# A change to a kernel

A Trainium2 kernel in raw Bass. Each change is traced through the code before it is run; then its result is given, and at the end why.

## The inputs

From the reference program:

~~~python
D_MODEL = 1024
BATCH = 1
SEQ = 512
DEPTH = 2
CHUNK = 64
N_EVEN = (DEPTH + 1) // 2
N_ODD = DEPTH // 2
D_MIX = D_MODEL
D_A = D_MIX // 2
A_HEADS = 8
A_HEAD_DIM = D_A // A_HEADS
A_CONV = 4
LRU_C = 8.0
D_B = D_MIX // 2
B_GROUPS = 8
B_GROUP_DIM = D_B // B_GROUPS
SGU_BLOCK = 128
N_HEADS = 16
HEAD_DIM = D_MODEL // N_HEADS
N_PREV_CHUNKS = 8
BAND = (N_PREV_CHUNKS + 1) * CHUNK
MAX_REL = 256
N_REL = 2 * MAX_REL + 1
D_FF = 2752
FFN_CONV = 3
EPS = 1e-6
NEG_INF = -1e30
kernel_name = "hybrid_rglru_sgu_bandattn_convffn"
~~~

The reference program's inputs, by name, type and shape:

~~~text
x: float32 [1, 512, 1024]
norm_ab: float32 [1, 1024]
w_in_ab: float32 [1, 1024, 2048]
lru_conv_w: float32 [1, 4, 512]
lru_conv_b: float32 [1, 512]
lru_gate_r_w: float32 [1, 8, 64, 64]
lru_gate_r_b: float32 [1, 512]
lru_gate_i_w: float32 [1, 8, 64, 64]
lru_gate_i_b: float32 [1, 512]
lru_lambda: float32 [1, 512]
sgu_ln_g: float32 [1, 512]
sgu_ln_b: float32 [1, 512]
sgu_w: float32 [1, 8, 128, 128]
sgu_b: float32 [1, 8, 128]
w_out_ab: float32 [1, 1024, 1024]
norm_attn: float32 [1, 1024]
w_qkv: float32 [1, 1024, 3072]
rel_bias: float32 [1, 16, 513]
w_o: float32 [1, 1024, 1024]
norm_ffn: float32 [2, 1024]
ffn_w_up: float32 [2, 1024, 5504]
ffn_conv_w: float32 [2, 3, 5504]
ffn_conv_b: float32 [2, 5504]
ffn_w_down: float32 [2, 2752, 1024]
norm_final: float32 [1024]
~~~

## The kernel

This version passes the check below. Parts that the changes do not touch are left out, as marked.

~~~python
from contextlib import ExitStack
import numpy as np
import concourse.bass as bass
from concourse import mybir
F32 = mybir.dt.float32
F32R = mybir.dt.float32r
ACT = mybir.ActivationFunctionType
ALU = mybir.AluOpType
P = 128
D = 1024
T = 512
KT = D // P
# ... lines 13 to 16 left out
D_A = 512
MT_A = D_A // P
# ... lines 19 to 25 left out
MASKED = 1e30
RAW = 6
RING = 3
UNIT = KT * P
FIRST = UNIT // 2
WARM_UP = 14
ROW = 2048
FIRST_TILES = [(unit, k) for unit in range(2) for k in range(KT)]
STAT_AT = 4
U_AX, U_BU = 0, 9
U_BV, U_GATES = [4, 5, 7, 8], 6
U_AG, U_SGU = [13, 14, 16, 17], 15
U_OUT = 18
U_UP = [U_OUT + KT, 0]
U_DOWN = [U_UP[0] + 2 * FF_PAIRS + 1, 0]
U_QKV = U_DOWN[0] + 3 * KT
U_WO = U_QKV + 3 * PAIRS
U_UP[1] = U_WO + KT
U_DOWN[1] = U_UP[1] + 2 * FF_PAIRS + 1
UNITS = U_DOWN[1] + 3 * KT
DOWN_KT = [8, 8, FF_KT - 16]
N_NORMS = 5
C_GAIN = 0
HALF = T // 2
OUT_POOL = 3
C_FFN = C_GAIN + N_NORMS * KT
FFN_COLS = FF_KT * 8
C_LRU = C_FFN + 2 * FFN_COLS
N_PARAMS = C_LRU + MT_A * 8
EXT = T + P
EXT_CLIP = T - MAX_REL - 1
STAT_BANK = 7
# ... lines 58 to 63 stand in the diff
SGU_BANKS = [4, 6, 7]
OUT_AHEAD = 2
UP_BANKS = [0, 1, 2, 5, 6, 7]
CONV_BANKS = [3, 4]
ATT_PROJ_BANKS = [0, 1]
SCORE_BANKS = [[2, 3], [4, 5], [6, 7]]
V_TAIL = 4
V_TAIL_FIRST = 6
FINAL_BANKS = [4, 5]
FINAL_STAT_BANKS = [7, 6]
V_BANK = 7
AV_BANKS = [2, 7]
RES_BANKS = [[6, 2] + [3, 4] * 3, [3, 4] * 4, [0, 1] + [3, 4] * 3, [3, 4] * 4]
Y_ORDER = [4, 5, 6, 7, 0, 1, 2, 3]
SCORE_GROUPS = [[(3, 0)], [(2, 0), (0, 384)], [(1, 0)]]
SCORE_STEPS = [(hh, i) for hh in range(2) for group in SCORE_GROUPS for i, _ in group]
P_OFF = [0, 128, 384, 768]
P_COLS = 1280
TR_GROUPS = [[(hh, i, j) for i, j in blocks] for hh in range(2)
             for blocks in ([(0, 0), (1, 0), (2, 0), (3, 0)], [(1, 1), (2, 1), (3, 1), (3, 3)])]
TR_GROUPS.append([(hh, i, 2) for hh in range(2) for i in (2, 3)])
TR_BANKS = [2, 4, 3, 5, 6]
TR_EACH = 1 + len(TR_GROUPS)
KEY_OFF = [0, 512, 1024, 896]
class Steps:
    def __init__(self, sem):
        self.sem, self.n, self.turn, self.per = sem, 0, None, 0
    def enter(self, turn, per):
        self.turn, self.per, self.at = turn, per, self.n
    def leave(self, turns):
        assert self.n - self.at == self.per, (self.n - self.at, self.per)
        self.n, self.turn = self.at + turns * self.per, None
    def value(self):
        return self.n if self.turn is None else self.turn * self.per + self.n
def trunk(nc, x_in, weights, params, rel_rev, ln_g, ln_b, sgu_b, out):
    ctx = ExitStack()
    with ctx:
        def persistent(name, shape, dt):
            return ctx.enter_context(nc.sbuf_tensor(name, shape, dt))
        def sem(name):
            return ctx.enter_context(nc.semaphore(name))
# ... lines 105 to 120 left out
        lru_rate = small[:, 18:22]
        ln_mv = small[:, 22:30].rearrange("p (n c) -> p n c", c=2)
        ln_var = small[:, 30:34]
        ln_rstd = small[:, 34:38]
        ln_tmp = small[:, 38:42]
# ... lines 126 to 131 left out
        lru_rate2 = small[:, 62:66]
# ... lines 133 to 136 left out
        with ExitStack() as phase:
# ... lines 138 to 144 left out
            mxh = mixer("mxh", [P, MT_A, T], F32R)
            mxl = mixer("mxl", [P, MT_A, T], F32R)
            axc = mixer("axc", [P, MT_A, T], F32)
            rec = mixer("rec", [P, MT_A, T], F32)
            vg = mixer("vg", [P, MT_A, T], F32)
            gu = mixer("gu", [P, T], F32)
            lng = mixer("lng", [P, D_A], F32)
            lnb = mixer("lnb", [P, D_A], F32)
# ... lines 153 to 172 left out
            kh = att_mem("kh", [P, T], F32R)
            kl = att_mem("kl", [P, T], F32R)
            vv = att_mem("vv", [P, 4, 2, P], F32R)
            pth = att_mem("pth", [P, 2, P_COLS], F32R)
            ptl = att_mem("ptl", [P, 2, P_COLS], F32R)
            p_sb = att_mem("p_sb", [P, 2, P_COLS], F32)
            q_sb = att_mem("q_sb", [P, T], F32)
            k_sb = att_mem("k_sb", [P, T], F32)
            v_sb = att_mem("v_sb", [P, T], F32)
            o_sb = att_mem("o_sb", [P, T], F32)
            bias = att_mem("bias", [P, 2, 2, T], F32)
        bank = [ctx.enter_context(nc.psum_tensor(f"bank{i}", [P, T], F32)) for i in range(8)]
        ext_d = nc.dram_tensor("ext_scratch", (HEADS, EXT), F32).ap()
        bias_d = nc.dram_tensor("bias_scratch", (HEADS, P, T), F32).ap()
        raw_in = [sem(f"raw_in{i}") for i in range(RAW)]
        x_in_sem = [sem(f"x_in{i}") for i in range(KT)]
        half_in = [sem(f"half_in{i}") for i in range(2)]
        half_hi, half_lo, warm_ready, lru_in = (sem(n) for n in ("half_hi", "half_lo", "warm_ready", "lru_in"))
        gains_in, rate_done = sem("gains_in"), sem("rate_done")
        par_in, rel_in, ext_out, bias_out = sem("par_in"), sem("rel_in"), sem("ext_out"), sem("bias_out")
        mask_out, ln_in, out_done = sem("mask_out"), sem("ln_in"), sem("out_done")
        bias_in = [sem(f"bias_in{i}") for i in range(2)]
        w_hi, w_lo, w_used = sem("w_hi"), sem("w_lo"), sem("w_used")
        x_ready, x_hi, x_lo, x_sq, x_acc = (sem(n) for n in ("x_ready", "x_hi", "x_lo", "x_sq", "x_acc"))
        stat_mm, root_done, col_done, spread_mm, rstd_done = (
            sem(n) for n in ("stat_mm", "root_done", "col_done", "spread_mm", "rstd_done"))
        dve_step, pool_step = sem("dve_step"), sem("pool_step")
        const_done, ident_done, maskt_done, ext_done = (
            sem(n) for n in ("const_done", "ident_done", "maskt_done", "ext_done"))
        lam_abs, lam_exp, ax_scaled, ax_tap, ax_conv, ax_hi, ax_lo = (
            sem(n) for n in ("lam_abs", "lam_exp", "ax_scaled", "ax_tap", "ax_conv", "ax_hi", "ax_lo"))
# ... lines 204 to 211 stand in the diff
        up_free, conv_done, silu_done, prod_done, act_hi, act_lo = (
            [sem(f"{n}{layer}") for layer in range(2)]
            for n in ("up_free", "conv_done", "silu_done", "prod_done", "act_hi", "act_lo"))
        qkv_out, qk_hi, qk_lo, score_mm, score_out, exp_done, p_norm = (
            sem(n) for n in ("qkv_out", "qk_hi", "qk_lo", "score_mm", "score_out", "exp_done", "p_norm"))
        ptr_mm, ptr_hi, ptr_lo, av_mm, o_half, o_sum, o_hi, o_lo, rsum_inv = (
            sem(n) for n in ("ptr_mm", "ptr_hi", "ptr_lo", "av_mm", "o_half", "o_sum", "o_hi", "o_lo", "rsum_inv"))
        final_mm, x_last, final_sq, out_dve, out_pool = (
            sem(n) for n in ("final_mm", "x_last", "final_sq", "out_dve", "out_pool"))
        def gain(norm, m):
            return par[:, bass.ds(m + (C_GAIN + norm * KT), 1)] if not isinstance(m, int) \
                else par[:, C_GAIN + norm * KT + m:C_GAIN + norm * KT + m + 1]
        def lru_par(m, k):
            return par[:, C_LRU + 8 * m + k:C_LRU + 8 * m + k + 1]
        def tile_of(buf, m):
            return buf[:, m] if isinstance(m, int) else buf[:, bass.ds(m, 1), :]
        def proj_bank(c, turn, which):
            if (c, turn, which) == (0, 0, 2):
                return V_BANK
            return ATT_PROJ_BANKS[(c + which) % 2]
        def score_bank(c, turn, g, hh):
            if (c, turn, g, hh) == (0, 0, 2, 1):
                return ATT_PROJ_BANKS[0]
            return SCORE_BANKS[g][hh]
        def transposed(buf, t):
            if t == TR_EACH - 1:
                return buf[:, :, 1024:1280]
            return buf[:, (t - 1) // 2, 512 * ((t - 1) % 2):512 * ((t - 1) % 2) + 512]
        def transposed_bank(t):
            src = bank[V_BANK if t == 0 else TR_BANKS[t - 1]][:]
            return src.rearrange("p (h n) -> p h n", h=2) if t == TR_EACH - 1 else src
        block = ctx.enter_context(nc.Block())
        @block.sync
        def _(sp):
# ... lines 246 to 270 left out
            sp.dma_start(lnb[:], bass.AP(ln_b.tensor, 0, [[0, P], [1, D_A]])).then_inc(ln_in, 16)
# ... lines 272 to 300 left out
        def _(pool):
            steps = Steps(pool_step)
            def link(ins):
                ins.then_inc(pool_step, 1)
                steps.n += 1
                pool.wait_ge(pool_step, steps.value())
            def split_lo(c, turn=0):
                pool.wait_ge(w_hi, c + 1 + RAW * turn)
                low, high = (w[:, c % RING].rearrange("p k c -> p (k c)") for w in (wl, wh))
                nc.gpsimd.tensor_tensor(low[:, 0:FIRST], raw[:, c % RAW, 0:FIRST], high[:, 0:FIRST], ALU.subtract)
                nc.gpsimd.tensor_tensor(low[:, FIRST:], raw[:, c % RAW, FIRST:], high[:, FIRST:],
                                        ALU.subtract).then_inc(w_lo, 1)
# ... lines 313 to 315 left out
            link(nc.gpsimd.memset(ident[:], 0.0))
            nc.gpsimd.affine_select(out=ident[:], in_=ident[:], compare_op=ALU.not_equal, fill=1.0, base=0,
                                    pattern=[[-1, P]], channel_multiplier=1).then_inc(ident_done, 1)
            for c in range(2):
                low, high = (w[:, c].rearrange("p k c -> p (k c)") for w in (wl, wh))
                pool.wait_ge(half_hi, c + 1)
                nc.gpsimd.tensor_tensor(low[:, 0:FIRST], raw[:, c, 0:FIRST], high[:, 0:FIRST], ALU.subtract
                                        ).then_inc(half_lo, 1)
                pool.wait_ge(w_hi, c + 1)
                nc.gpsimd.tensor_tensor(low[:, FIRST:], raw[:, c, FIRST:], high[:, FIRST:], ALU.subtract
                                        ).then_inc(w_lo, 1)
            def conv_lo(m):
                pool.wait_ge(ax_hi, m + 1)
                nc.gpsimd.tensor_tensor(mxl[:, m], axc[:, m], mxh[:, m], ALU.subtract).then_inc(ax_lo, 1)
            def v_split_lo(n):
                pool.wait_ge(v_hi, n + 1)
                nc.gpsimd.tensor_tensor(mxl[:, n], vg[:, n], mxh[:, n], ALU.subtract).then_inc(v_lo, 1)
            def y_split_lo(s):
                y = Y_ORDER[s]
                pool.wait_ge(y_hi, s + 1)
                nc.gpsimd.tensor_tensor(yl[:, y], (rec if y < MT_A else vg)[:, y % MT_A], yh[:, y],
                                        ALU.subtract).then_inc(y_lo, 1)
            split_lo(2)
            nc.gpsimd.memset(maskt[:], MASKED).then_inc(maskt_done, 1)
            for c in range(3, 6):
                split_lo(c)
            conv_lo(0)
            split_lo(6)
            for m in range(1, MT_A):
                conv_lo(m)
            for c in range(7, 13):
                split_lo(c)
            v_split_lo(0)
            split_lo(13)
            v_split_lo(1)
            pool.wait_ge(raw_in[U_SGU % RAW], 16 * (U_SGU // RAW + 1))
            pool.wait_ge(w_lo, 14)
            pool.wait_ge(v_lo, 2)
            nc.gpsimd.memset(raw[CHUNK:P, U_SGU % RAW].rearrange("p (g i) -> p g i", g=GROUPS)[:, :, 0:CHUNK],
# ... lines 355 to 362 stand in the diff
            y_split_lo(1)
            split_lo(17)
            y_split_lo(2)
            y_split_lo(3)
            split_lo(18)
            y_split_lo(4)
            y_split_lo(5)
            split_lo(19)
            y_split_lo(6)
            y_split_lo(7)
            split_lo(20)
            assert U_OUT == 3 * RAW
            for c in range(U_OUT + 3, 4 * RAW):
                split_lo(c)
            with pool.Fori(1, UNITS // RAW - 3) as turn:
                for c in range(3 * RAW, 4 * RAW):
                    split_lo(c, turn)
            pool.wait_ge(x_hi, 5 * KT - 1)
            for half in range(2):
                pool.wait_ge(rstd_done, 5 + half)
                cols = slice(HALF * half, HALF * half + HALF)
                for m in range(OUT_POOL):
                    nc.gpsimd.tensor_tensor(x[:, m, cols], x[:, m, cols], rstd[:, cols], ALU.mult).then_inc(out_pool, 1)
        @block.scalar
        def _(act):
            def split_hi(c, turn=0):
                if c >= UNITS:
                    return
                act.wait_ge(raw_in[c % RAW], 16 * (c // RAW + 1) + 16 * turn)
                if c == U_SGU:
                    act.wait_ge(sgu_masked, 1)
                if c >= RING:
                    act.wait_ge(w_used, c - (RING - 1) + RAW * turn)
                nc.scalar.activation(wh[:, c % RING].rearrange("p k c -> p (k c)"), raw[:, c % RAW],
                                     ACT.Copy).then_inc(w_hi, 1)
            def norm_hi(norm, m):
                nc.scalar.activation(tile_of(xh, m), tile_of(x, m), ACT.Copy, scale=gain(norm, m)).then_inc(x_hi, 1)
            def square_free(norm, m):
                act.wait_ge(x_acc, norm * KT + m - 1)
            def norm_square(norm, m, even):
                xm = tile_of(x, m)
                nc.scalar.activation(tile_of(sq, even) if isinstance(m, int) else sq[:, even:even + 1, :],
                                     xm, ACT.Square).then_inc(x_sq, 1)
            def norm_tile(norm, m, even):
                xm = tile_of(x, m)
                square_free(norm, m)
                if norm < 4:
                    norm_hi(norm, m)
                norm_square(norm, m, even)
                if norm == 4:
                    nc.scalar.activation(xm, xm, ACT.Copy, scale=gain(norm, m)).then_inc(x_hi, 1)
            def statistics(norm):
                act.wait_ge(stat_mm, norm + 1)
                nc.scalar.activation(root, bank[STAT_BANK][:, 0:4], ACT.Sqrt, bias=eps).then_inc(root_done, 1)
                act.wait_ge(spread_mm, norm + 1)
                nc.scalar.activation(rstd[:], bank[STAT_BANK][:], ACT.Copy).then_inc(rstd_done, 1)
            def preload(func, at=None):
                nc.scalar.activation(idle2 if at is None else idle_mix[:, at:at + 1], idle, func)
            def half_hi_part(c):
                act.wait_ge(half_in[c], 16)
                nc.scalar.activation(wh[:, c].rearrange("p k c -> p (k c)")[:, 0:FIRST], raw[:, c, 0:FIRST],
                                     ACT.Copy).then_inc(half_hi, 1)
            def other_half_hi(c):
                act.wait_ge(raw_in[c], 16)
                nc.scalar.activation(wh[:, c].rearrange("p k c -> p (k c)")[:, FIRST:], raw[:, c, FIRST:],
                                     ACT.Copy).then_inc(w_hi, 1)
            def first_hi(m):
                act.wait_ge(x_in_sem[m], 16)
                norm_hi(0, m)
# ... lines 432 to 449 stand in the diff
                dst = bank[SQUARE_BANKS[(m - 1) % 4]] if m else acc
                nc.scalar.activation(dst[:], x[:, m], ACT.Square).then_inc(x_sq, 1)
            split_hi(3)
            split_hi(4)
            statistics(0)
            def conv_tap(m):
                act.wait_ge(ax_scaled, m + 1)
                nc.scalar.activation(bank[MIX_BANKS[m]][:], axp[:, m % 2, 3:3 + T], ACT.Identity,
                                     scale=lru_par(m, 3), bias=lru_par(m, 4)).then_inc(ax_tap, 1)
            def conv_hi(m):
                act.wait_ge(ax_conv, m + 1)
                nc.scalar.activation(mxh[:, m], axc[:, m], ACT.Copy).then_inc(ax_hi, 1)
            conv_tap(0)
            conv_tap(1)
            split_hi(5)
            conv_hi(0)
            conv_tap(2)
            conv_hi(1)
            conv_tap(3)
            split_hi(6)
            conv_hi(2)
            conv_hi(3)
            split_hi(7)
            def sigmoids(m):
                for g in range(2):
                    item = 2 * m + g
                    if item < 2 * MT_A - 1:
                        act.wait_ge(gates_mm, item + 1)
                    else:
                        act.wait_ge(w_used, U_GATES + 1)
                    ps = bank[MIX_BANKS[item % 4]][:]
                    nc.scalar.activation(ps if g else rec[:, m], ps, ACT.Sigmoid,
                                         bias=lru_par(m, 5 + g)).then_inc(gate_sig, 1)
            def tanh_rate(m):
                act.wait_ge(gate_sig, 2 * m + 1)
                nc.scalar.activation(expm[:, m], rec[:, m], ACT.Tanh, scale=lru_rate[:, m:m + 1]).then_inc(tanh_done, 1)
# ... lines 486 to 492 stand in the diff
            sigmoids(2)
            sigmoids(3)
            tanh_rate(2)
            tanh_rate(3)
            for m in range(MT_A):
                if m >= 2:
                    act.wait_ge(ix_done, m + 1)
                nc.scalar.activation(bank[DECAY_BANKS[m]][:], rec[:, m], ACT.Exp, scale=lru_rate2[:, m:m + 1]
                                     ).then_inc(decay2_done, 1)
            split_hi(9)
            for m in range(MT_A):
                nc.scalar.activation(decay[:, m], rec[:, m], ACT.Exp, scale=lru_rate[:, m:m + 1]).then_inc(decay_done, 1)
            split_hi(10)
            preload(ACT.Gelu_apprx_tanh, 3)
            for n in range(4):
                if n < 3:
                    act.wait_ge(bv_mm, n + 1)
                else:
                    act.wait_ge(w_used, U_BV[3] + 1)
                ps = bank[BV_BANKS[n]][:]
                nc.scalar.activation(ps, ps, ACT.Gelu_apprx_tanh, scale=rstd_col[:, n:n + 1]).then_inc(gelu_v, 1)
            split_hi(11)
            preload(ACT.Sqrt, 4)
            act.wait_ge(ln_var_done, 1)
            nc.scalar.activation(ln_rstd, ln_var, ACT.Sqrt).then_inc(ln_root, 1)
            for m in range(MT_A):
                if m == 0:
                    act.wait_ge(expm_done, MT_A)
                if m >= 2:
                    act.wait_ge(u_done, m - 1)
                nc.scalar.activation(bank[ROOT_BANKS[m % 2]][:], expm[:, m], ACT.Sqrt, scale=-1.0).then_inc(expm_root, 1)
# ... lines 524 to 530 stand in the diff
                nc.scalar.activation(ps if m < MT_A - 1 else gu[:], ps, ACT.Gelu_apprx_tanh).then_inc(gelu_u, 1)
            def gelu_gate(m):
                act.wait_ge(ag_scaled, m + 1)
                ps = bank[AG_BANKS[m]][:]
                nc.scalar.activation(ps, ps, ACT.Gelu_apprx_tanh).then_inc(gelu_g, 1)
            def split_y(s):
                act.wait_ge(y_prod, s + 1)
                src = rec if Y_ORDER[s] < MT_A else vg
                nc.scalar.activation(yh[:, Y_ORDER[s]], src[:, Y_ORDER[s] % MT_A], ACT.Copy).then_inc(y_hi, 1)
            v_split_hi(0)
            v_split_hi(1)
            split_hi(13)
            v_split_hi(2)
            v_split_hi(3)
            preload(ACT.Gelu_apprx_tanh, 5)
            gelu_up(0)
            gelu_up(1)
            split_hi(14)
            gelu_up(2)
            split_hi(U_SGU)
            gelu_up(3)
            gelu_gate(0)
            split_hi(16)
            split_y(0)
            split_y(1)
            split_hi(17)
            for s in range(2, 5):
                split_y(s)
            gelu_gate(1)
            split_hi(18)
            split_y(5)
            gelu_gate(2)
# ... lines 563 to 573 left out
            def ffn(layer):
                preload(ACT.Silu)
                base = U_UP[layer]
                def gate_up(j, turn):
# ... lines 578 to 582 left out
                    nc.scalar.activation(tile_of(ah, j + 3 * turn),
                                         bank[CONV_BANKS[1]][:].rearrange("p (a t) -> p a t", a=1),
                                         ACT.Copy).then_inc(act_hi[layer], 1)
# ... lines 586 to 592 left out
                nc.scalar.activation(ah[0:FF_TAIL, FF_PAIRS], cu[0:FF_TAIL], ACT.Copy).then_inc(act_hi[layer], 1)
# ... lines 594 to 609 left out
            preload(ACT.Exp)
# ... lines 611 to 617 left out
            def split_qk(c, turn, which):
                act.wait_ge(qkv_out, 3 * c + which + 1 + 6 * turn)
                nc.scalar.activation((kh if which else qh)[:], (k_sb if which else q_sb)[:],
                                     ACT.Copy).then_inc(qk_hi, 1)
            def exponentials(c, turn):
                for s, (hh, i) in enumerate(SCORE_STEPS):
                    act.wait_ge(score_out, 8 * c + s + 1 + 16 * turn)
                    blk = p_sb[:, hh, P_OFF[i]:P_OFF[i] + P * (i + 1)]
                    nc.scalar.activation(blk, blk, ACT.Exp, scale=-1.0, bias=neg_min[:, 4 * hh + i:4 * hh + i + 1],
                                         accum_out=psums[:, 4 * hh + i:4 * hh + i + 1]).then_inc(exp_done, 1)
            def split_transposed(c, turn, t):
# ... lines 629 to 631 left out
                if t == 0:
                    nc.scalar.activation(vv[:, :, :, 0:HD], transposed_bank(t).rearrange("p (j h d) -> p j h d", j=4, h=2),
                                         ACT.Copy).then_inc(ptr_hi, 1)
                    return
                nc.scalar.activation(transposed(pth, t), transposed_bank(t), ACT.Copy).then_inc(ptr_hi, 1)
            def half_o(c, turn, hh):
# ... lines 638 to 641 left out
                nc.scalar.activation(o_sb[half], bank[AV_BANKS[hh]][other, :], ACT.Copy).then_inc(o_half, 1)
            def split_o(c, turn):
                act.wait_ge(o_sum, 2 * c + 2 + 4 * turn)
                pair = c + 2 * turn
                if isinstance(turn, int):
                    nc.scalar.activation(oh[:, pair], o_sb[:], ACT.Copy).then_inc(o_hi, 1)
                else:
                    nc.scalar.activation(oh[:, bass.ds(pair, 1), :], o_sb[:].rearrange("p (a t) -> p a t", a=1),
                                         ACT.Copy).then_inc(o_hi, 1)
# ... lines 651 to 683 left out
            preload(ACT.Sqrt)
            act.wait_ge(x_acc, 5 * KT - 2)
            for half in range(2):
# ... lines 687 to 691 left out
                nc.scalar.activation(root[:, col2], stat[:, 0:2], ACT.Sqrt, bias=eps).then_inc(root_done, 1)
                act.wait_ge(spread_mm, 5 + half)
                nc.scalar.activation(rstd[:, cols], stat[:, 0:HALF], ACT.Copy).then_inc(rstd_done, 1)
        @block.vector
        def _(dve):
            steps = Steps(dve_step)
            def link(ins):
                ins.then_inc(dve_step, 1)
                steps.n += 1
                dve.wait_ge(dve_step, steps.value())
            stt = nc.vector.scalar_tensor_tensor
            tt = nc.vector.tensor_tensor
            ts = nc.vector.tensor_scalar
            def norm_lo(norm, m):
                dve.wait_ge(x_hi, norm * KT + m + 1)
                stt(tile_of(xl, m), tile_of(x, m), gain(norm, m), tile_of(xh, m),
                    ALU.mult, ALU.subtract).then_inc(x_lo, 1)
            def norm_add(norm, m, even):
                dve.wait_ge(x_sq, norm * KT + m + 1)
                if norm or m:
                    dve.wait_ge(x_acc, norm * KT + m)
                tt(acc[:], acc[:], sq[:, even], ALU.add).then_inc(x_acc, 1)
            def norm_tile(norm, m, even):
                if norm < 4:
                    norm_lo(norm, m)
                norm_add(norm, m, even)
            def inverse_root(stat, at):
                r, t = rstd_col[:, at], newt[:, at]
                link(nc.vector.reciprocal(r, root[:, at]))
                link(tt(t, r, r, ALU.mult))
                link(stt(t, stat, EPS, t, ALU.add, ALU.mult))
                link(ts(t, t, -0.5, 1.5, ALU.mult, ALU.add))
                tt(r, r, t, ALU.mult).then_inc(col_done, 1)
            def statistics(norm):
                dve.wait_ge(root_done, norm + 1)
                inverse_root(bank[STAT_BANK][:, 0:4], slice(0, 4))
                link(nc.vector.memset(acc[:], 0.0))
                dve.wait_ge(rstd_done, norm + 1)
# ... lines 730 to 752 stand in the diff
                dve.wait_ge(x_sq, m + 1)
                if m > 1:
                    dve.wait_ge(x_acc, m)
                tt(acc[:], acc[:], bank[SQUARE_BANKS[(m - 1) % 4]][:], ALU.add).then_inc(x_acc, 1 if m > 1 else 2)
            statistics(0)
            dve.wait_ge(par_in, 16)
            def conv_scale(m):
                dve.wait_ge(w_used, U_AX + m + 1)
                if m >= 2:
                    dve.wait_ge(ax_conv, m - 1)
                tt(axp[:, m % 2, A_CONV - 1:], bank[MIX_BANKS[m]][:], rstd[:], ALU.mult).then_inc(ax_scaled, 1)
            def conv_taps(m):
                ps, src = bank[MIX_BANKS[m]][:], axp[:, m % 2]
                dve.wait_ge(ax_tap, m + 1)
                link(stt(ps, src[:, 2:2 + T], lru_par(m, 2), ps, ALU.mult, ALU.add))
                link(stt(ps, src[:, 1:1 + T], lru_par(m, 1), ps, ALU.mult, ALU.add))
                stt(axc[:, m], src[:, 0:T], lru_par(m, 0), ps, ALU.mult, ALU.add).then_inc(ax_conv, 1)
            conv_scale(0)
            conv_scale(1)
            conv_taps(0)
            conv_scale(2)
            conv_taps(1)
# ... lines 775 to 781 stand in the diff
            for m in range(MT_A):
                gated_input(m)
            for m in range(MT_A):
                dve.wait_ge(tanh_done, m + 1)
                dve.wait_ge(decay2_done, m + 1)
                stt(expm[:, m], bank[DECAY_BANKS[m]][:], 1.0, expm[:, m], ALU.add, ALU.mult).then_inc(expm_done, 1)
            dve.wait_ge(rel_in, 16)
            link(ts(ext[:, 0:EXT_CLIP], relt[:, 0:1].to_broadcast([HEADS, EXT_CLIP]), -1.0, None, ALU.mult))
            ts(ext[:, EXT_CLIP:EXT], relt[:, 0:EXT - EXT_CLIP], -1.0, None, ALU.mult).then_inc(ext_done, 1)
            for n in range(4):
                dve.wait_ge(gelu_v, n + 1)
                link(nc.vector.bn_stats(bn6[:, n], bank[BV_BANKS[n]][:]))
                link(nc.vector.bn_aggr(ln_mv[:, n], bn6[:, n]))
            ts(ln_var, ln_mv[:, :, 1], EPS, None, ALU.add).then_inc(ln_var_done, 1)
            def scan_input(m):
                dve.wait_ge(expm_root, m + 1)
                tt(axc[:, m], bank[ROOT_BANKS[m % 2]][:], axc[:, m], ALU.mult).then_inc(u_done, 1)
            def recurrence(m):
                dve.wait_ge(decay_done, m + 1)
                dve.wait_ge(u_done, m + 1)
                link(nc.vector.tensor_tensor_scan(rec[:, m], decay[:, m], axc[:, m], 0.0, ALU.mult, ALU.add))
            dve.wait_ge(ln_root, 1)
            link(nc.vector.reciprocal(ln_rstd, ln_rstd))
            link(tt(ln_tmp, ln_rstd, ln_rstd, ALU.mult))
            link(tt(ln_tmp, ln_tmp, ln_var, ALU.mult))
            link(ts(ln_tmp, ln_tmp, -0.5, 1.5, ALU.mult, ALU.add))
            link(tt(ln_rstd, ln_rstd, ln_tmp, ALU.mult))
            for m in range(MT_A):
                scan_input(m)
            dve.wait_ge(ln_in, 16 * 4)
            for n in range(4):
# ... lines 813 to 823 stand in the diff
            recurrence(1)
            recurrence(2)
            scale_in_place(U_BU + 3, MIX_BANKS[3], bu_scaled)
            recurrence(3)
            scale_in_place(U_AG[0], AG_BANKS[0], ag_scaled)
            def gated_product(m):
                dve.wait_ge(gelu_g, m + 1)
                tt(rec[:, m], rec[:, m], bank[AG_BANKS[m]][:], ALU.mult).then_inc(y_prod, 1)
            for gp in range(GROUPS // 2):
                for half in range(2):
                    item = 2 * gp + half
                    if item < GROUPS - 1:
                        dve.wait_ge(sgu_mm, item + 1)
                    else:
                        dve.wait_ge(w_used, U_SGU + 1)
                    ps = bank[SGU_BANKS[item % 3]][:].rearrange("p (n g i) -> p n g i", n=2, g=2)
                    for g in range(2):
                        rows = slice(64 * g, 64 * g + 64)
                        ins = tt(vg[rows, gp, half * 256:half * 256 + 256].rearrange("p (n i) -> p n i", n=2),
                                 ps[rows, :, g, :], sgb[rows, gp:gp + 1, :].to_broadcast([64, 2, P]), ALU.add)
                        if g:
                            ins.then_inc(sgu_free, 1)
                        else:
                            ins.then_inc(dve_step, 1)
                            steps.n += 1
                dve.wait_ge(dve_step, steps.value())
                dve.wait_ge(sgu_free, 2 * gp + 2)
                dve.wait_ge(gelu_u, gp + 1)
                tt(vg[:, gp], vg[:, gp], bank[MIX_BANKS[gp]][:] if gp < MT_A - 1 else gu[:], ALU.mult).then_inc(y_prod, 1)
            gated_product(0)
            for m in range(1, MT_A):
                scale_in_place(U_AG[m], AG_BANKS[m], ag_scaled)
                gated_product(m)
            def residual_tiles(first_unit, stage):
                for m in range(KT):
                    dve.wait_ge(w_used, first_unit + m + 1)
                    tt(x[:, m], x[:, m], bank[RES_BANKS[stage][m]][:], ALU.add).then_inc(x_ready, 1)
                    norm_tile(stage + 1, m, m % 2)
                statistics(stage + 1)
            def ffn(layer):
                base = U_UP[layer]
                for b in ub:
                    link(nc.vector.memset(b[:, 0:2], 0.0))
                def conv(t, turn, u, c, at):
                    dve.wait_ge(w_used, base + t + 1 + RAW * turn)
                    tt(u[:, 2:], bank[UP_BANKS[t % 6]][:], rstd[:], ALU.mult).then_inc(up_free[layer], 1)
# ... lines 870 to 872 left out
                    link(ts(c[:], u[:, 2:2 + T], tap[2], tap[3], ALU.mult, ALU.add))
                    link(stt(c[:], u[:, 1:1 + T], tap[1], c[:], ALU.mult, ALU.add))
                    stt(c[:], u[:, 0:T], tap[0], c[:], ALU.mult, ALU.add).then_inc(conv_done[layer], 1)
                cols = C_FFN + layer * FFN_COLS
                with dve.Fori(0, FF_PAIRS // 3) as turn:
                    steps.enter(turn, 12)
                    for j in range(3):
# ... lines 880 to 884 left out
                        tt(up[:], cg[:], up[:], ALU.mult).then_inc(prod_done[layer], 1)
                        dve.wait_ge(act_hi[layer], j + 1 + 3 * turn)
                        pair = j + 3 * turn
                        tt(al[:, bass.ds(pair, 1), :], up[:].rearrange("p (a t) -> p a t", a=1),
                           ah[:, bass.ds(pair, 1), :], ALU.subtract).then_inc(act_lo[layer], 1)
# ... lines 890 to 893 left out
                link(nc.vector.tensor_copy(cu[0:FF_TAIL], cg[FF_TAIL:P]))
                dve.wait_ge(silu_done[layer], FF_KT)
                tt(cu[0:FF_TAIL], cg[0:FF_TAIL], cu[0:FF_TAIL], ALU.mult).then_inc(prod_done[layer], 1)
                dve.wait_ge(act_hi[layer], FF_KT)
                tt(ah[FF_TAIL:P, FF_PAIRS], cu[0:FF_TAIL], ah[0:FF_TAIL, FF_PAIRS],
                   ALU.subtract).then_inc(act_lo[layer], 1)
                stage = 1 + 2 * layer
                base_d = U_DOWN[layer]
                def down(mm, turn):
# ... lines 903 to 905 left out
                    ps = bank[RES_BANKS[stage][mm]][:]
                    tt(xm, xm, ps if isinstance(m, int) else ps.rearrange("p (a t) -> p a t", a=1),
                       ALU.add).then_inc(x_ready, 1)
# ... lines 909 to 918 left out
            def qkv_evacuate(c, turn, which):
                dve.wait_ge(w_used, U_QKV + 3 * c + which + 1 + RAW * turn)
                ps = bank[proj_bank(c, turn, which)]
                if which < 2 and (c >= 1 or not isinstance(turn, int)):
                    dve.wait_ge(qk_lo, 2 * c + which - 1 + 4 * turn)
                if which == 0:
                    stt(q_sb[:], ps[:], -(HD ** -0.5), rstd[:], ALU.mult, ALU.mult).then_inc(qkv_out, 1)
                else:
                    tt((k_sb, v_sb)[which - 1][:], ps[:], rstd[:], ALU.mult).then_inc(qkv_out, 1)
            def qk_split_lo(c, turn, which):
                dve.wait_ge(qk_hi, 2 * c + which + 1 + 4 * turn)
                hi, lo = (kh, kl) if which else (qh, ql)
                tt(lo[:], (k_sb if which else q_sb)[:], hi[:], ALU.subtract).then_inc(qk_lo, 1)
            def scores(c, turn, g, hh):
# ... lines 933 to 938 left out
                for i, col in SCORE_GROUPS[g]:
                    n = P * (i + 1)
                    nc.vector.tensor_tensor_reduce(
                        out=p_sb[:, hh, P_OFF[i]:P_OFF[i] + n],
                        in0=bank[score_bank(c, turn, g, hh)][:, col:col + n], in1=bias[:, c % 2, hh, T - n:T],
                        scale=1.0, scalar=3.0e38, op0=ALU.add, op1=ALU.min,
                        accum_out=neg_min[:, 4 * hh + i:4 * hh + i + 1]).then_inc(score_out, 1)
            def normalise(c, turn, hh):
                dve.wait_ge(exp_done, 8 * c + 4 * hh + 4 + 16 * turn)
                r = psums[:, 4 * hh:4 * hh + 4]
                nc.vector.reciprocal(r, r).then_inc(rsum_inv, 1)
                dve.wait_ge(rsum_inv, 2 * c + hh + 1 + 4 * turn)
                for h, i in SCORE_STEPS:
                    if h == hh:
                        blk = p_sb[:, hh, P_OFF[i]:P_OFF[i] + P * (i + 1)]
                        ts(blk, blk, psums[:, 4 * hh + i:4 * hh + i + 1], None, ALU.mult).then_inc(p_norm, 1)
            def transposed_split_lo(c, turn, t):
                dve.wait_ge(ptr_hi, TR_EACH * c + t + 1 + 2 * TR_EACH * turn)
                if t == 0:
                    tt(vv[:, :, :, HD:P], transposed_bank(t).rearrange("p (j h d) -> p j h d", j=4, h=2),
                       vv[:, :, :, 0:HD], ALU.subtract).then_inc(ptr_lo, 1)
                    return
                tt(transposed(ptl, t), transposed_bank(t), transposed(pth, t), ALU.subtract).then_inc(ptr_lo, 1)
            def o_add(c, turn, hh):
                dve.wait_ge(o_half, 2 * c + hh + 1 + 4 * turn)
                half = slice(HD * hh, HD * hh + HD)
                tt(o_sb[half], bank[AV_BANKS[hh]][half, :], o_sb[half], ALU.add).then_inc(o_sum, 1)
            def o_split_lo(c, turn):
                dve.wait_ge(o_hi, c + 1 + 2 * turn)
                pair = c + 2 * turn
                if isinstance(turn, int):
                    tt(ol[:, pair], o_sb[:], oh[:, pair], ALU.subtract).then_inc(o_lo, 1)
                else:
                    tt(ol[:, bass.ds(pair, 1), :], o_sb[:].rearrange("p (a t) -> p a t", a=1),
                       oh[:, bass.ds(pair, 1), :], ALU.subtract).then_inc(o_lo, 1)
# ... lines 974 to 1007 left out
            for half in range(2):
# ... lines 1009 to 1011 left out
                tt(last, last, bank[FINAL_BANKS[half]][:, 0:HALF], ALU.add).then_inc(x_last, 1)
# ... lines 1013 to 1017 left out
                for m in range(OUT_POOL, KT - 1):
                    tt(x[:, m, cols], x[:, m, cols], rstd[:, cols], ALU.mult).then_inc(out_dve, 1)
                stt(last, last, gain(4, KT - 1), rstd[:, cols], ALU.mult, ALU.mult).then_inc(out_dve, 1)
        @block.tensor
        def _(pe):
# ... lines 1023 to 1083 left out
            def v_tile(u, a):
# ... lines 1085 to 1089 left out
                for n in range(4):
                    ins = product(bank[BV_BANKS[n]][:], xh[:, k, P * n:P * n + P], xl[:, k, P * n:P * n + P], *wide,
                                  k == 0, k == KT - 1)
                    if k == KT - 1 and n < 3:
                        ins.then_inc(bv_mm, 1)
                if a == 1:
                    ins.then_inc(w_used, 1)
            def gate_items(ms):
                slot = U_GATES % RING
                for m in ms:
                    pe.wait_ge(ax_lo, m + 1)
                    for g in range(2):
                        item = 2 * m + g
                        if item < 4:
                            pe.wait_ge(ax_conv, item + 1)
                        else:
                            if g:
                                pe.wait_ge(ix_done, m - 1)
                            else:
                                pe.wait_ge(gate_sig, 2 * (m - 2) + 1)
                        k = g * MT_A + m
                        ins = product(bank[MIX_BANKS[item % 4]][:], wh[:, slot, k], wl[:, slot, k],
                                      mxh[:, m], mxl[:, m], True, True)
                        ins.then_inc(w_used if item == 2 * MT_A - 1 else gates_mm, 1)
            pe.wait_ge(rstd_done, 1)
            v_tile(0, 0)
            v_tile(0, 1)
            v_tile(1, 0)
            pe.wait_ge(w_lo, U_GATES + 1)
            gate_items([0, 1])
            v_tile(1, 1)
            gate_items([2, 3])
            for u in range(2, 4):
                v_tile(u, 0)
                v_tile(u, 1)
            pe.wait_ge(expm_done, 1)
            whole(U_BU, MIX_BANKS[0])
            pe.wait_ge(expm_done, 3)
            whole(U_BU + 1, MIX_BANKS[1])
            pe.wait_ge(u_done, 3)
            whole(U_BU + 2, MIX_BANKS[2])
            pe.wait_ge(u_done, 4)
            whole(U_BU + 3, MIX_BANKS[3])
            pe.wait_ge(ln_affine, 1)
            whole(U_AG[0], AG_BANKS[0])
            def mix_items(items):
                slot = U_SGU % RING
# ... lines 1137 to 1145 stand in the diff
                        ins = product(bank[SGU_BANKS[item % 3]][:, 256 * n:256 * n + 256],
                                      mxh[:, 2 * half + n, P * gp:P * gp + P], mxl[:, 2 * half + n, P * gp:P * gp + P],
                                      wh[:, slot, 2 * gp:2 * gp + 2].rearrange("p a b -> p (a b)"),
                                      wl[:, slot, 2 * gp:2 * gp + 2].rearrange("p a b -> p (a b)"), True, True)
                    ins.then_inc(w_used if item == GROUPS - 1 else sgu_mm, 1)
            pe.wait_ge(w_lo, U_SGU + 1)
            mix_items(range(3))
            pe.wait_ge(gelu_u, 4)
            tiles(bank[AG_BANKS[1]][:], U_AG[1], range(4), True, False, (xh, xl))
            mix_items(range(3, 6))
            tiles(bank[AG_BANKS[1]][:], U_AG[1], range(4, KT), False, True, (xh, xl)).then_inc(w_used, 1)
            mix_items(range(6, GROUPS))
            pe.wait_ge(y_prod, 1)
            whole(U_AG[2], AG_BANKS[2])
            pe.wait_ge(y_prod, 2)
            whole(U_AG[3], AG_BANKS[3])
            def residual_start(unit, banks, src, order, ready):
                for b in range(OUT_AHEAD):
                    pe.wait_ge(w_lo, unit + b + 1)
                    for n, k in enumerate(order[:-1]):
                        if b == 0:
                            ready(n)
                        tiles(bank[banks[b]][:], unit + b, [k], n == 0, False, src)
                ready(KT - 1)
                for b in range(OUT_AHEAD):
                    tiles(bank[banks[b]][:], unit + b, [order[-1]], False, True, src).then_inc(w_used, 1)
            def residual_rest(unit, stage, src, first):
                for m in range(first, KT):
                    if RES_BANKS[stage][m] == RES_BANKS[stage][m - 2]:
                        pe.wait_ge(x_ready, stage * KT + m - 1)
                    whole(unit + m, RES_BANKS[stage][m], src=src)
# ... lines 1177 to 1304 left out
            def next_pair(c, turn):
                first = (c, turn) == (0, 0)
                done, ahead = (V_TAIL_FIRST, KT - V_TAIL_FIRST) if first else (V_TAIL, 0)
                def fill(n):
# ... lines 1309 to 1314 left out
                    elif n == 1:
# ... lines 1316 to 1335 left out
            def last_pair(n):
# ... lines 1337 to 1341 left out
                elif n == 1:
# ... lines 1343 to 1417 left out
~~~

## The check

Each version is built for the chip and then run in the instruction-level simulator with its race detector on. The run must end, and the outputs must be finite and agree with the reference within bounds. A version can fail by a data race, a semaphore race, a deadlock, NaN or inf, wrong values, a read of memory that it has not written, or a refusal by the build. The simulator fills memory that was never written with NaN and refuses most reads of bytes that still belong to an earlier tile. The race detector takes semaphore waits and drains, with what follows from them, as order. Queue order serves between TensorE's matmuls and transposes, except in the row-tile case below; on another engine it does not order a compute instruction's write after an earlier compute instruction's read, whatever the distance. It also counts as data races, when nothing orders them, two engines on one PSUM bank and 32-partition quadrant, reads included; two matmuls from different row tiles of one tiling mode into one bank and quadrant; and two Pool instructions in which different Q7 cores both read or both write the same 16 partitions, the cores being counted from each operand's start partition. A wait on an engine's compute instruction covers its earlier compute instructions. Most reads of SBUF or PSUM bytes last written under another tensor's name are refused, padding included.

## Change 1, to the kernel above

~~~diff
--- before.py
+++ after.py
@@ -58,6 +58,7 @@
 MIX_BANKS = [0, 1, 2, 5]
 BV_BANKS = [3, 4, 6, 7]
 SQUARE_BANKS = [3, 4, 5, 6]
+LAM_BANK = 6
 DECAY_BANKS = [0, 2, 1, 5]
 ROOT_BANKS = [2, 5]
 AG_BANKS = [3, 5, 0, 1]
@@ -204,8 +205,8 @@
         gates_mm, gate_sig, ix_done, tanh_done, decay2_done, expm_done, expm_root, u_done, decay_done = (
             sem(n) for n in ("gates_mm", "gate_sig", "ix_done", "tanh_done", "decay2_done", "expm_done", "expm_root",
                              "u_done", "decay_done"))
-        bv_mm, gelu_v, ln_var_done, ln_root, ln_norm, ln_affine, v_hi, v_lo = (
-            sem(n) for n in ("bv_mm", "gelu_v", "ln_var_done", "ln_root", "ln_norm", "ln_affine", "v_hi", "v_lo"))
+        bv_mm, gelu_v, ln_var_done, ln_root, ln_norm, ln_affine, v_hi, v_lo, v_lo_dve = (
+            sem(n) for n in ("bv_mm", "gelu_v", "ln_var_done", "ln_root", "ln_norm", "ln_affine", "v_hi", "v_lo", "v_lo_dve"))
         bu_scaled, ag_scaled, sgu_masked, sgu_mm, sgu_free, gelu_u, gelu_g, y_prod, y_hi, y_lo = (
             sem(n) for n in ("bu_scaled", "ag_scaled", "sgu_masked", "sgu_mm", "sgu_free", "gelu_u", "gelu_g", "y_prod",
                              "y_hi", "y_lo"))
@@ -355,8 +356,6 @@
                              0.0).then_inc(sgu_masked, 1)
             pool.wait_ge(sgu_masked, 1)
             split_lo(14)
-            v_split_lo(2)
-            v_split_lo(3)
             split_lo(U_SGU)
             split_lo(16)
             y_split_lo(0)
@@ -432,18 +431,19 @@
             act.dma_start(par[:, C_LRU:], params[:, C_LRU:]).then_inc(lru_in, 16)
             act.wait_ge(const_done, 3)
             preload(ACT.Exp, 0)
+            act.wait_ge(lam_abs, 1)
+            nc.scalar.activation(ln_tmp, ln_var, ACT.Exp, scale=-1.0).then_inc(lam_exp, 1)
+            preload(ACT.Sqrt, 1)
             half_hi_part(0)
             act.wait_ge(gains_in, 16)
             first_hi(0)
-            act.wait_ge(lam_abs, 1)
-            nc.scalar.activation(ln_tmp, ln_var, ACT.Exp, scale=-1.0).then_inc(lam_exp, 1)
             other_half_hi(0)
-            preload(ACT.Sqrt, 1)
             for m in range(1, KT):
                 first_hi(m)
             half_hi_part(1)
             other_half_hi(1)
             split_hi(2)
+            act.wait_ge(rate_done, 1)
             for m in range(KT):
                 if m >= 5:
                     act.wait_ge(x_acc, m - 3)
@@ -486,7 +486,6 @@
             preload(ACT.Sigmoid, 2)
             sigmoids(0)
             sigmoids(1)
-            act.wait_ge(rate_done, 1)
             tanh_rate(0)
             tanh_rate(1)
             split_hi(8)
@@ -524,7 +523,7 @@
             split_hi(12)
             def v_split_hi(n):
                 act.wait_ge(ln_affine, n + 1)
-                nc.scalar.activation(mxh[:, n], vg[:, n], ACT.Copy).then_inc(v_hi, 1)
+                nc.scalar.activation(mxh[:, n], vg[:, n] if n < 2 else bank[BV_BANKS[n]][:], ACT.Copy).then_inc(v_hi, 1)
             def gelu_up(m):
                 act.wait_ge(bu_scaled, m + 1)
                 ps = bank[MIX_BANKS[m]][:]
@@ -730,23 +729,23 @@
             nc.vector.memset(yh[:, 0].bitcast(F32), 0.0).then_inc(warm_ready, 1)
             link(nc.vector.memset(axp[:, :, 0:A_CONV - 1], 0.0))
             lam = par[:, C_LRU:C_LRU + 8 * MT_A].rearrange("p (m k) -> p m k", k=8)[:, :, 7]
+            num, den, ratio2, series = ln_tmp, ln_rstd, ln_var, bank[LAM_BANK][:, 0:4]
             dve.wait_ge(lru_in, 16)
             link(ts(lru_rate, lam, -1.0, None, ALU.mult))
             tt(ln_var, lam, lru_rate, ALU.max).then_inc(lam_abs, 1)
-            def decay_rate():
-                dve.wait_ge(lam_exp, 1)
-                link(ts(ln_var, ln_tmp, 2.0, None, ALU.add))
-                link(nc.vector.reciprocal(ln_var, ln_var))
-                link(tt(ln_tmp, ln_tmp, ln_var, ALU.mult))
-                link(tt(ln_var, ln_tmp, ln_tmp, ALU.mult))
-                link(ts(ln_rstd, ln_var, 1.0 / 17, None, ALU.mult))
-                for k in range(15, 2, -2):
-                    link(stt(ln_rstd, ln_rstd, 1.0 / k, ln_var, ALU.add, ALU.mult))
-                link(stt(ln_rstd, ln_rstd, 1.0, ln_tmp, ALU.add, ALU.mult))
-                link(ts(lru_rate, lru_rate, 0.0, None, ALU.max))
-                link(stt(lru_rate, ln_rstd, 2.0, lru_rate, ALU.mult, ALU.add))
-                link(ts(lru_rate, lru_rate, -8.0, None, ALU.mult))
-                ts(lru_rate2, lru_rate, 2.0, None, ALU.mult).then_inc(rate_done, 1)
+            dve.wait_ge(lam_exp, 1)
+            link(ts(den, num, 2.0, None, ALU.add))
+            link(nc.vector.reciprocal(den, den))
+            link(tt(num, num, den, ALU.mult))
+            link(tt(ratio2, num, num, ALU.mult))
+            link(ts(series, ratio2, 1.0 / 17, None, ALU.mult))
+            for k in range(15, 2, -2):
+                link(stt(series, series, 1.0 / k, ratio2, ALU.add, ALU.mult))
+            link(stt(series, series, 1.0, num, ALU.add, ALU.mult))
+            link(ts(lru_rate, lru_rate, 0.0, None, ALU.max))
+            link(stt(lru_rate, series, 2.0, lru_rate, ALU.mult, ALU.add))
+            link(ts(lru_rate, lru_rate, -8.0, None, ALU.mult))
+            ts(lru_rate2, lru_rate, 2.0, None, ALU.mult).then_inc(rate_done, 1)
             for m in range(KT):
                 norm_lo(0, m)
             for m in range(1, KT):
@@ -775,7 +774,6 @@
             conv_scale(3)
             conv_taps(2)
             conv_taps(3)
-            decay_rate()
             def gated_input(m):
                 dve.wait_ge(gate_sig, 2 * m + 2)
                 tt(axc[:, m], axc[:, m], bank[MIX_BANKS[(2 * m + 1) % 4]][:], ALU.mult).then_inc(ix_done, 1)
@@ -813,11 +811,16 @@
                 ps = bank[BV_BANKS[n]][:]
                 stt(ps, ps, ln_mv[:, n, 0:1], lng[:], ALU.subtract, ALU.mult).then_inc(ln_norm, 1)
                 dve.wait_ge(ln_norm, n + 1)
-                stt(vg[:, n], ps, ln_rstd[:, n:n + 1], lnb[:], ALU.mult, ALU.add).then_inc(ln_affine, 1)
+                stt(vg[:, n] if n < 2 else ps, ps, ln_rstd[:, n:n + 1], lnb[:], ALU.mult, ALU.add).then_inc(ln_affine, 1)
+            def v_split_lo(n):
+                dve.wait_ge(v_hi, n + 1)
+                tt(mxl[:, n], bank[BV_BANKS[n]][:], mxh[:, n], ALU.subtract).then_inc(v_lo_dve, 1)
             def scale_in_place(unit, b, done):
                 dve.wait_ge(w_used, unit + 1)
                 tt(bank[b][:], bank[b][:], rstd[:], ALU.mult).then_inc(done, 1)
             scale_in_place(U_BU, MIX_BANKS[0], bu_scaled)
+            v_split_lo(2)
+            v_split_lo(3)
             scale_in_place(U_BU + 1, MIX_BANKS[1], bu_scaled)
             recurrence(0)
             scale_in_place(U_BU + 2, MIX_BANKS[2], bu_scaled)
@@ -1137,9 +1140,11 @@
                 for item in items:
                     gp, half = item // 2, item % 2
                     if item < 2:
-                        pe.wait_ge(v_lo, 2 * half + 2)
-                    if item < 3:
-                        pe.wait_ge(ln_affine, item + 2)
+                        pe.wait_ge(v_lo_dve if half else v_lo, 2)
+                    if item == 0:
+                        pe.wait_ge(ln_affine, 2)
+                    elif item < 3:
+                        pe.wait_ge(v_lo_dve, item)
                     else:
                         pe.wait_ge(sgu_free, item - 2)
                     for n in range(2):
~~~

### Trace

1. The diff, in order.
 - `LAM_BANK = 6` names a PSUM bank.
 - `v_lo_dve` is one new semaphore.
 - Pool loses `v_split_lo(2)` and `v_split_lo(3)`, so its `v_lo` stops at 2.
 - ScalarE moves the Exp for the LRU rate and the Sqrt preload ahead of `half_hi_part(0)`, and takes `rate_done` before the squares instead of before `tanh_rate(0)`.
 - `v_split_hi(n)` reads banks 6 and 7 for n = 2, 3 instead of `vg`.
 - VectorE runs the rate series early, inline, with its accumulator `series` in bank 6, columns 0:4.
 - The `decay_rate()` call goes.
 - The second layer-norm `stt` stays in PSUM for n = 2, 3.
 - VectorE gains `v_split_lo(2)` and `v_split_lo(3)`, writing `mxl[:, 2]` and `mxl[:, 3]`.
 - TensorE's waits for `mix_items` 1 and 2 change.

2. Early chain: can it deadlock? ScalarE issues the `lru_in` DMA, waits `const_done` 3, preloads, then waits `lam_abs` 1. VectorE waits `lru_in` 16, links `lru_rate`, and increments `lam_abs`; neither step needs ScalarE compute. ScalarE then runs Exp and `lam_exp` becomes 1. VectorE runs the series and `rate_done` becomes 1 with no further foreign wait. ScalarE's `act.wait_ge(rate_done, 1)` comes after `split_hi(2)`, which has c < RING and so takes no `w_used` wait. VectorE's later `norm_lo(0, m)` waits on `x_hi`, which ScalarE produces before that point. No cycle exists.

3. Data of the series. `num` is `ln_tmp`, written by Exp and read after `lam_exp`. `den` is `ln_rstd`, written first by `ts(den, num, 2.0, ...)`. `ratio2` is `ln_var`, which ScalarE's Exp read; VectorE overwrites it after `lam_exp` 1, so the earlier read is ordered. `series` is first written by `link(ts(series, ratio2, 1.0 / 17, ...))`. The loop runs k = 15, 13, ..., 3, each reading and writing `series`, each linked. The following `stt` adds 1.0 and multiplies by `num`. The old code had x in `ln_tmp`, reused `ln_var` first for the reciprocal and then for x², and used `ln_rstd` as accumulator; the arithmetic is the same. Each instruction has one PSUM tensor input at most, and writes fp32, as the Trainium skill on PSUM requires of VectorE.

4. Does bank 6 meet another engine during the series? ScalarE writes `bank[SQUARE_BANKS[(m - 1) % 4]]`: m = 1 gives 3, m = 2 gives 4, m = 3 gives 5, m = 4 gives 6. All squares follow the new `rate_done` wait, and `rate_done` is the last series instruction, so that closes ScalarE. For TensorE, the warm-up and first-tile lines are left out. The printed waits of the passing version still help: ScalarE wrote square m = 4 into bank 6 after only DMA, `const_done`, `lam_abs` and similar waits, none of which comes from TensorE. An early TensorE write to bank 6 would therefore have raced with that square already. `FIRST_TILES` covers units 0 and 1, whose banks as read by `conv_scale` are 0 and 1. Later bank 6 is `BV_BANKS[2]`, after `rstd_done` 1, which follows the squares.

5. Removed wait before `tanh_rate(0)`. `lru_rate` and `lru_rate2` are now complete at the `rate_done` wait earlier in ScalarE's own stream. No later writer of these columns is printed. Closed. `ln_var`, `ln_rstd` and `ln_tmp` are next written by VectorE in the layer-norm part, long after.

6. Layer norm in PSUM. For n = 2: `stt(ps, ps, ln_mv..., lng)` increments `ln_norm`, VectorE waits `ln_norm` 3, then `stt(ps, ps, ln_rstd..., lnb)` rewrites bank 6 and raises `ln_affine` to 3. For n = 3 the same happens in bank 7, to 4. ScalarE's `v_split_hi(2)` waits `ln_affine` 3 and reads bank 6. VectorE is then at most in bank 7, or past it in bank 0 for `scale_in_place(U_BU)`. `v_split_hi(3)` waits `ln_affine` 4 and reads bank 7 while VectorE may read bank 6 for `v_split_lo(2)`: different banks. The Trainium skill puts a collision at bank and quadrant, so this is clear.

7. VectorE's `v_split_lo(2)` waits `v_hi` 3, hence ScalarE's read of bank 6 and write of `mxh[:, 2]`, hence `ln_affine` 3. `v_split_lo(3)` waits `v_hi` 4. Can the wait hang? ScalarE reaches `v_split_hi(2)` after `split_hi(13)`, which needs `w_used` 11, unit 10. TensorE's unit 10 needs `expm_done` 3, already given by VectorE, and `w_lo` for unit 10, which Pool gives before `v_split_lo(0)`. Neither needs a later `bu_scaled`. Then `gelu_up(0)` needs `bu_scaled` 1, issued before the new splits, and `gelu_up(1)` needs 2, issued after them. No cycle.

8. Old contents of `mxl[:, 2]` and `mxl[:, 3]`: written by Pool's `conv_lo`, read by TensorE in `gate_items`. VectorE passed `gated_input(3)`, which waits `gate_sig` 8. The sigmoid of item 7 waited `w_used` U_GATES + 1, so all gate matmuls ended, and those followed `ax_lo`. Write after read and after write are both ordered.

9. TensorE. Item 0, bank 4: waits `v_lo` 2 and `ln_affine` 2; bank 4's last VectorE read is the n = 1 `stt`. It reads `mxh`, `mxl` 0 and 1: Pool's two increments cover them. Item 1, bank 6, half 1: waits `v_lo_dve` 2, then 1; both splits have read banks 6 and 7, and ScalarE's reads precede them. It reads `mxl` 2 and 3, ready. Item 2, bank 7: `v_lo_dve` 2, met. Item 3 goes on with `sgu_free` 1. A single engine increments `v_lo_dve`, both times on a compute instruction, so no semaphore race. Does TensorE's wait block VectorE? VectorE reaches the splits before any `sgu_mm` wait.

10. `vg[:, 2]` and `vg[:, 3]` are no longer written by layer norm. Their next printed access is the SGU add, `vg[rows, gp, half * 256:...]`; two halves and two row sets fill all 128 by 512 elements before the product reads them. No NaN arises. For gp = 0, 1 the overwrite follows `sgu_mm`, which follows `v_lo` 2, so the ScalarE and Pool reads of `vg` ended.

11. Pool. The printed `pool.wait_ge(v_lo, 2)` is still met. The mask memset is followed by its own wait on `sgu_masked`, and `split_lo(14)` next waits `w_hi` 15; removing two subtractions drops `v_hi` waits, `mxl` writes and the `v_lo` increments above 2. Any wait for `v_lo` above 2 in left-out lines cannot be checked; the printed ones need 2 at most.

12. Weighing: every new access has an ordering edge and no printed wait became unreachable. The riskiest is the use of bank 6 by `series`, closed against ScalarE by `act.wait_ge(rate_done, 1)`; second is bank 6 and 7 reuse by the SGU matmuls, closed by `pe.wait_ge(v_lo_dve if half else v_lo, 2)`. The forecast is a pass, with the left-out warm-up lines as the remaining doubt.

Verdict before the run: it passes the check (chance of passing: 88 in 100).

### Result

The version passed the check.

## Why change 1 passed

A near version failed with a data race:

~~~text
PsumBankConflict: PSUM bank conflict (core 0): Activation WRITE(bank6) and the earlier DVE READ(bank6) both use PSUM bank 6, partitions 0-31, and nothing orders them: the earlier instruction is DVE instruction #19 and engine Activation is only synchronized with DVE instructions through #4.
[cut]
~~~

From that version to this one:

~~~diff
--- before.py
+++ after.py
@@ -444,4 +444,5 @@
             other_half_hi(1)
             split_hi(2)
+            act.wait_ge(rate_done, 1)
             for m in range(KT):
                 if m >= 5:
@@ -486,5 +487,4 @@
             sigmoids(0)
             sigmoids(1)
-            act.wait_ge(rate_done, 1)
             tanh_rate(0)
             tanh_rate(1)
~~~

The riskiest spot is PSUM bank 6 in the early phase. VectorE keeps `series` in `bank[LAM_BANK][:, 0:4]`, and ScalarE's square for m = 4 writes `bank[SQUARE_BANKS[(m - 1) % 4]]`, which is also bank 6. That square takes no `x_acc` wait, since `if m >= 5` skips it. The line that orders the two is `act.wait_ge(rate_done, 1)` after `split_hi(2)`: `rate_done` is raised by the last instruction of the rate chain, `ts(lru_rate2, ...)`, so every use of `series` has ended.

The near version has that wait only before `tanh_rate(0)`, after the squares. Its message names an Activation write to bank 6 against the earlier DVE instruction #19 reading bank 6, with Activation synchronized only through DVE #4. The write is likely the m = 4 square, the read likely one of the `series` steps, and #4 likely the `lam_abs` instruction.

The rule comes from the message and the PSUM skill page: two engines on one bank and quadrant, reads included, need an order. The later reuse of banks 6 and 7 is held by VectorE's `v_hi` waits and TensorE's `v_lo_dve` waits. The simulator pass settles nothing about the chip.

The trace in hindsight. Step 4 decided it: the squares follow `rate_done`, the line the near version lacks there. Step 5 has one false claim, "next written by VectorE in the layer-norm part": `ln_rstd` is next written by ScalarE, `nc.scalar.activation(ln_rstd, ln_var, ACT.Sqrt)`. That write waits `ln_var_done`, a later VectorE increment, so the conclusion stands. Step 4 rested on left-out warm-up lines, by inference from the passing kernel; step 11 left unseen `v_lo` waits open. The pass settles both for the checker.

To carry over. When scratch moves into a PSUM bank that another engine writes later, find that engine's first write to the bank and check that a wait on the scratch's last use precedes it, not merely the first use of the result.
